# A change to a kernel

A Trainium2 kernel in raw Bass. Each change is traced through the code before it is run; then its result is given, and at the end why.

## The inputs

From the reference program:

~~~python
D_MODEL = 1024
BATCH = 1
SEQ = 256
DEPTH = 1
HEAD_DIM = 64
MIX_WIDTH = D_MODEL
A_WIDTH = D_MODEL // 4
A_HEADS = A_WIDTH // HEAD_DIM
A_DK = HEAD_DIM
A_DV = HEAD_DIM
B_WIDTH = D_MODEL // 2
B_BLOCKS = B_WIDTH // HEAD_DIM
B_CONV = 4
LRU_C = 8.0
C_WIDTH = MIX_WIDTH - A_WIDTH - B_WIDTH
C_HEADS = C_WIDTH // HEAD_DIM
C_DV = HEAD_DIM
C_DK = C_DV // 2
C_GATE_RANK = 16
C_GATE_NORM = 16.0
CHUNK = 64
D_FF = 2688
FFN_CONV = 3
EPS = 1e-6
F_FLOOR = 1e-20
IN_SIZES = (A_HEADS * A_DK, A_HEADS * A_DK, A_HEADS * A_DV, A_HEADS * A_DV,
            B_WIDTH, B_WIDTH,
            C_HEADS * C_DK, C_HEADS * C_DK, C_WIDTH, C_WIDTH, C_GATE_RANK)
IN_SPLITS = tuple(int(s) for s in np.cumsum(IN_SIZES)[:-1])
IN_COLS = int(sum(IN_SIZES))
DEPTH_2 = 2
BLK = 128
GRID_W = 64
WIN_HEADS = 4
WIN_KV_HEADS = 2
WINDOW = 128
MLA_HEADS = 4
MLA_Q_RANK = 256
MLA_KV_RANK = 128
MLA_NOPE = 64
MLA_ROPE = 32
MLA_V = 64
AX_HEADS = 4
AX_KV_HEADS = 2
DIFF_HEADS = 4
DIFF_QK = 32
def setup_inputs(seed=0):
    out = dict(first_inputs(seed))
    for name, value in second_inputs(seed + 1).items():
        if name != "x":
            out[name + "_2"] = value
    return out
def setup_inputs(seed=0):
    import zlib
    import numpy as np
    out = dict(_drawn_inputs(seed))
    spreads = {}
    factors = {'hgrn_norm': 3.765,
     'rg_b_a': 8.0,
     'rg_b_x': 4.866,
     'gla_b_gate': 4.128,
     'gla_norm': 3.719,
     'win_sink_2': 8.0,
     'mla_q_norm_2': 8.0,
     'mla_kv_norm_2': 8.0,
     'ax_q_norm_2': 8.0,
     'ax_k_norm_2': 8.0,
     'diff_subln_2': 8.0}
    for name, (base, spread) in spreads.items():
        noise = np.random.default_rng([zlib.crc32(name.encode()), seed]).standard_normal(out[name].shape)
        drawn = base * np.exp(spread * noise) if base else spread * noise
        out[name] = jnp.asarray(drawn.astype(out[name].dtype))
    for name, factor in factors.items():
        out[name] = (out[name] * factor).astype(out[name].dtype)
    return out
~~~

## The kernel

This version passes the check below. Parts that the changes do not touch are left out, as marked.

~~~python
from contextlib import ExitStack
import numpy as np
import concourse.bass as bass
from concourse import mybir
from concourse.alu_op_type import AluOpType as ALU
F32 = mybir.dt.float32
BF16 = mybir.dt.bfloat16
I32 = mybir.dt.int32
F32R = mybir.dt.float32r
ACT = mybir.ActivationFunctionType
X = mybir.AxisListType.X
P = 128
S = 256
M = S // P
D = 1024
KD = D // P
HALF = 512
# ... lines 18 to 35 left out
WIN_Q, WIN_K, WIN_V = 0, 256, 384
MLA_Q, MLA_KV, MLA_KR = 512, 768, 896
AX_Q, AX_K, AX_V = 928, 1184, 1312
DF_Q, DF_K, DF_V = 1440, 1696, 1952
NOPE, ROPE = 64, 32
DFF2 = 2816
FT2 = DFF2 // P
# ... lines 43 to 53 stand in the diff
FFN_FIRST = [sum(FFN_TILES[:f]) for f in range(len(FFN_TILES))]
TAIL = 4
RING = 4
DOWN_LAG = (2, 1)
T_ORDER = [A_Q, A_F, C_Q, B_X, B_X + 256, B_G, B_G + 256]
TOK_ORDER = [A_I, A_G, C_V, C_G]
CHUNKS = ([("t", 0, j) for j in range(len(T_ORDER))] + [("tok", 0, j) for j in range(len(TOK_ORDER))]
          + [("out", 0, j) for j in range(4)] + [("ffn", 0, j) for j in range(FT1)])
for _l in range(LAYERS):
    CHUNKS += [("ffn", 1 + 2 * _l, j) for j in range(FT2)]
    CHUNKS += [("in2", _l, j) for j in range(len(IN2_CHUNKS))] + [("out2", _l, j) for j in range(4)]
    CHUNKS += [("ffn", 2 + 2 * _l, j) for j in range(FT2)]
CHUNK_NO = {c: i for i, c in enumerate(CHUNKS)}
# ... lines 67 to 69 left out
PAR_AT = {name: sum(n for _, n in PARS[:i]) for i, (name, _) in enumerate(PARS)}
N_PAR = sum(n for _, n in PARS)
GAINS = [("ax_q_norm_2", 64), ("ax_k_norm_2", 64), ("diff_subln_2", 64), ("win_sink_2", 4), ("lam", 128), ("init", 2)]
KINDS = ["win", "ax", "dif", "mla"]
SLOTS = [(kind, m, pr) for kind in KINDS for m in range(M) for pr in range(4 if kind == "dif" else 2)]
UNITS = [(kind, m, pr) for kind in KINDS for m in range(M) for pr in range(2)]
SLOTS_OF = [[v for v in range(len(SLOTS)) if SLOTS[v][:2] == (kind, m) and (SLOTS[v][2] // 2 if kind == "dif" else SLOTS[v][2]) == pr]
# ... lines 77 to 87 left out
OUT_PAIRS = {"out": ((2, 4), (0, 6)), "out2": ((0, 4), (2, 6))}
PROB_RING = 4
# ... lines 90 to 122 left out
        self.sem, self.n, self.at, self.counted = sem, 0, {}, False
    def one(self, event=None, by=1):
        self.n += by
        self.at[event] = self.n
        return by
# ... lines 128 to 134 left out
def program(nc, A, C, out):
    ctx = ExitStack()
    with ctx:
        def sb(name, shape, dt=F32):
            return ctx.enter_context(nc.sbuf_tensor(name, shape, dt))
        bank = [ctx.enter_context(nc.psum_tensor(f"bank{i}", [P, HALF], F32)) for i in range(8)]
# ... lines 141 to 154 left out
        wt_high, wt_low_v, wt_low_p = signal("weights_high"), signal("weights_low_vector"), signal("weights_low_pool")
        dn_high, dn_low = signal("down_high"), signal("down_low")
        t_done, tok_done = signal("feature_product_done"), signal("token_product_done")
# ... lines 158 to 163 left out
        x_added, var_done, dev_done, scale_done = (signal(n) for n in ("x_added", "variance_done", "deviation_done", "scale_done"))
        normed_a, normed_v = signal("normed_scalar"), signal("normed_vector")
        h_turned = signal("h_transposed")
        h_high, h_low = signal("h_high"), signal("h_low")
# ... lines 168 to 195 left out
        st_gu = [sb(f"st_gu{i}", [P, KD * WCOLS]) for i in range(2)]
        hi_gu = [sb(f"hi_gu{i}", [P, KD * WCOLS], F32R) for i in range(2)]
        lo_gu = [sb(f"lo_gu{i}", [P, KD * WCOLS], F32R) for i in range(2)]
        st_dn = [sb(f"st_dn{i}", [P, D]) for i in range(2)]
        x = sb("x", [P, M, D])
        n = sb("n", [P, M, D])
        xT = sb("xT", [P, KD, 2, S], F32R)
        xTh, xTl = xT[:, :, 0, :], xT[:, :, 1, :]
        at_down = -(-nc.sbuf_base // 32) * 32
        hi_out3 = sb("hi_out3", [P, KD * WCOLS], F32R)
        lo_out3 = sb("lo_out3", [P, KD * WCOLS], F32R)
        at_proj = -(-nc.sbuf_base // 32) * 32
        proj = sb("proj", [P, M, IN2])
        def over(name, width, offset):
            return nc.alloc_sbuf_tensor_at(name, [P, width], F32R, offset=offset)
        hi_out2, lo_out2 = over("hi_out2", KD * WCOLS, at_proj), over("lo_out2", KD * WCOLS, at_proj + 4 * KD * WCOLS)
        hi_dn = [over(f"hi_dn{i}", D, (at_down, at_proj)[i // 2] + 4 * D * (i % 2)) for i in range(RING)]
        lo_dn = [over(f"lo_dn{i}", D, (at_down, at_proj)[i // 2] + 4 * (KD * WCOLS + D * (i % 2))) for i in range(RING)]
# ... lines 214 to 219 left out
        zeros = sb("zeros", [P, HALF], BF16)
# ... lines 221 to 224 left out
        gb = sb("gb", [P, 2, D])
# ... lines 226 to 231 left out
        gbo = sb("gbo", [P, M, D])
# ... lines 233 to 256 left out
        def all_partitions(ap1d, width):
            return ap1d.rearrange("(a n) -> a n", a=1).to_broadcast([P, width])
        c = Carve()
        o_tok = n
        ig = proj[:, :, 0:D]
# ... lines 262 to 265 left out
        ks = c(2, 3, S)
        zf = ks[:, 0, 0:2, :]
# ... lines 268 to 272 left out
        sil = n[:, :, HALF:D]
        spl, lb, oml, lbt = c(4), c(2), c(2), c(2)
        lr, wup = c(S), c(P)
        xpv = proj[:, :, D:D + 2 * (S + 4)].rearrange("p m (b s) -> p m b s", b=2)
# ... lines 277 to 280 left out
        wab = [t_[:, :, :].rearrange("p a b -> p (a b)").rearrange("p (b j) -> p b j", b=4) for t_ in (nonlin, act32)]
# ... lines 282 to 306 left out
        gains = c2(sum(width for _, width in GAINS))
        hq = c2(M, 16)
        hr = hq[:, :, 8:16]
        SCALE_A, SCALE_B, SCALE_C, SCALE_D = HD ** -0.5, (NOPE + ROPE) ** -0.5, HD ** -0.5, 32 ** -0.5
        gv, at = {}, 0
        for name, width in GAINS:
            gv[name] = gains[:, at:at + width]
            at += width
        lr_st, lr_hi, lr_lo = (t_[:, 0:KD * LR_RANK] for t_ in (st_dn[0], hi_dn[0], lo_dn[0]))
        wuq3 = st_dn[0][:, 0:768].rearrange("p (k n) -> p k n", k=2)
        wukv2 = st_dn[1][:, 0:HALF]
# ... lines 318 to 321 left out
        v_of = {"win": (proj, PWIN_V), "mla": (n, 768), "ax": (proj, PAX_V), "dif": (proj, PDF_V)}
# ... lines 323 to 325 left out
        def pair_smalls(v):
            at = v % PROB_RING
            return [small[:, 4 + PROB_RING * w + at:4 + PROB_RING * w + at + 2, 0:2] for w in range(4)]
        def prob_bank(u):
            return bank[7 if UNITS[u][0] == "mla" else 3]
# ... lines 331 to 341 stand in the diff
        low_by_pool = {CHUNK_NO["t", 0, 0]} | {CHUNK_NO["out2", l, 1] for l in range(LAYERS)}
        def outside_ring(c):
            kind, _, j = CHUNKS[c]
            return kind in ("out", "out2") and j >= 2 or kind == "in2" and j == 2
        def third_place(c):
            return CHUNKS[c][0] != "in2" and CHUNKS[c][2] == 2
        def high_of(c):
# ... lines 349 to 366 stand in the diff
            if heads is None:
                return [tuple(split_view(t_, c) for t_ in tensors)]
            staged = tensors[0][:, :].rearrange("p (k a b d) -> p b k a d", k=KD, a=heads, b=2)
            kept = [t_[:, :].rearrange("p (k b a d) -> p b k a d", k=KD, a=heads, b=2) for t_ in tensors[1:]]
            return [(staged[:, b], *(t_[:, b] for t_ in kept)) for b in range(2)]
# ... lines 372 to 378 stand in the diff
                return IN2_CHUNKS[j]
            return [({"t": T_ORDER, "tok": TOK_ORDER}[kind][j], width_of(c))]
        def half_source(c, i):
            kind, st, j = CHUNKS[c]
            w = A["w_out"][0] if kind == "out" else A["w_out_2"][st]
            b0 = OUT_PAIRS[kind][j // 2][i]
            return w[b0 * P:(b0 + 2) * P, (j % 2) * HALF:(j % 2 + 1) * HALF].rearrange("(k p) n -> p k n", p=P)
        def pair_source(c, w):
            _, f, j = CHUNKS[c]
# ... lines 388 to 401 left out
        def wait_low(eng, c):
            s = wt_low_p if c in low_by_pool else wt_low_v
            eng.wait_ge(s.sem, s[c])
# ... lines 405 to 415 left out
        def wait_used(eng, c):
            kind, st, j = CHUNKS[c]
            if kind == "ffn":
                eng.wait_ge(up_done.sem, up_done[tile_no(st, j)])
            elif kind == "t" or kind == "in2" and j in FEATURES2:
                eng.wait_ge(t_done.sem, t_done[c, 1 if width_of(c) == WCOLS else 0])
            else:
                eng.wait_ge(tok_done.sem, tok_done[c, 0 if kind == "out2" and j == 0 else 1])
        def hT_quad(t_, m, q):
            return t_[:, 4 * q:4 * q + 4, m * P:(m + 1) * P]
        NORMS = [(1.0, EPS1, False, None), (1.0, EPS1, False, ("out", 0)), (1.0, EPS1, False, ("ffn", 0))]
        for l in range(LAYERS):
            for st in (("ffn", 1 + 2 * l), ("out2", l), ("ffn", 2 + 2 * l)):
# ... lines 429 to 438 left out
        def wait_summed(eng, i, m, h):
# ... lines 440 to 442 left out
            else:
                eng.wait_ge(tok_done.sem, tok_done[CHUNK_NO[kind, st, 2 + h], m])
        def sync_program(sp):
            def load_cols(c):
# ... lines 447 to 449 left out
                if CHUNKS[c][0] in ("out", "out2"):
                    for i in range(2):
                        sp.dma_start(cols_view(st_gu[c % 2], c)[:, 2 * i:2 * i + 2, :], half_source(c, i)).then_inc(ld.sem, ld.dma(c if i else None))
                    return
                for c0, width in pieces_of(c):
                    sp.dma_start(cols_view(st_gu[c % 2], c)[:, :, at:at + width], cols_source(c, c0, width)).then_inc(
                        ld.sem, ld.dma(c if at + width == width_of(c) else None))
                    at += width
# ... lines 458 to 474 left out
            def norm_rows(i):
                sp.wait_ge(normed_v.sem, normed_v[i - 1, 1, 1])
                if i == 2:
                    sp.dma_start(gb[:, 0, :], all_partitions(A["norm_final"], D)).then_inc(norm_rows_loaded.sem, norm_rows_loaded.dma(i))
                else:
                    for w, name in enumerate(("ln_g_2", "ln_b_2")):
                        sp.dma_start(gb[:, w, :], all_partitions(A[name][(i - 3) // 3, (i - 3) % 3], D)).then_inc(
# ... lines 482 to 538 left out
            sp.dma_start(gb[:, 0, :], all_partitions(A["norm_ffn"][0], D)).then_inc(norm_rows_loaded.sem, norm_rows_loaded.dma(1))
            ffn_first_loads(0)
            sp.wait_ge(h_low.sem, h_low[1, 1, 1])
            ffn_loads(0)
            for l in range(LAYERS):
                ffn_first_loads(1 + 2 * l)
                ffn_loads(1 + 2 * l)
                for j in range(len(IN2_CHUNKS)):
# ... lines 547 to 551 left out
                for j in range(2):
                    load_cols(CHUNK_NO["out2", l, j])
                norm_rows(4 + 3 * l)
                for j in range(2, 4):
                    load_cols(CHUNK_NO["out2", l, j])
                ffn_first_loads(2 + 2 * l)
                if l + 1 < LAYERS:
                    sp.wait_ge(h_low.sem, h_low[("mix", l), 1, 1])
                    layer_vectors(l + 1)
                ffn_loads(2 + 2 * l)
            for m in range(M):
                for h in range(2):
                    sp.wait_ge(normed_v.sem, normed_v[LAST, m, h])
                    sp.dma_start(out[0, m * P:(m + 1) * P, h * HALF:(h + 1) * HALF], x[:, m, h * HALF:(h + 1) * HALF]).then_inc(
                        stored.sem, stored.dma((m, h)))
            sp.wait_ge(stored.sem, stored[1, 1])
        def pool_program(pool):
            def weights_low(c):
                pool.wait_ge(wt_high.sem, wt_high[c])
                for staged, high, low in split_views([st_gu[c % 2], high_of(c), low_of(c)], c):
# ... lines 572 to 579 left out
            def k_factors(lev):
# ... lines 581 to 588 left out
                pool.tensor_tensor(ks[:, z], gk, e3, ALU.mult).then_inc(k_decayed.sem, k_decayed.one(lev))
# ... lines 590 to 594 left out
            def axial_gains(l, m):
                axh = proj[:, m, PAX_Q:PAX_Q + 384].rearrange("p (h d) -> p h d", d=HD)
# ... lines 597 to 623 left out
            def key_rotation(l, m):
# ... lines 625 to 628 left out
                pool.tensor_copy(mkk[:, m, :, 64:96], bc(proj[:, m, PKR:PKR + 32], 1, 4)).then_inc(own_p.sem, own_p.one())
# ... lines 630 to 647 left out
        def tensor_program(pe):
# ... lines 649 to 659 left out
            def fill(b, count):
                for _ in range(count):
                    pe.matmul(bank[b][:, :], zeros[:, 0:P], zeros[:, :], start=True, stop=True, skip_group_check=True)
            def wait_h(event, m, k):
                if k % 4 == 0:
                    pe.wait_ge(h_low.sem, h_low[event, m, k // 4])
# ... lines 666 to 676 left out
            def t_block(c, z, b, first=False):
                hv, lv = (t_[c % 2][:, :].rearrange("p (k n) -> p k n", k=KD)[:, :, z * P:(z + 1) * P] for t_ in (hi_gu, lo_gu))
                if first:
                    pe.wait_ge(wt_high.sem, wt_high[c])
                    for k in range(KD):
                        if k % 2 == 0:
                            pe.wait_ge(h_high.sem, h_high[0, k // 2])
                        pe.matmul(bank[b][:, 0:S], hv[:, k, :], xTh[:, k, :], start=k == 0, stop=False)
                    for k in range(KD):
                        if k % 2 == 0:
                            pe.wait_ge(h_low.sem, h_low[0, k // 2])
# ... lines 688 to 696 left out
            def token_half(c, m, o, event=None):
                hv, lv = cols_view(high_of(c), c), cols_view(low_of(c), c)
                ms_ = slice(m * P, (m + 1) * P)
                wait_low(pe, c)
                for k in range(KD):
                    if event is not None:
                        wait_h(event, m, k)
                    i = mm3(o, (xTh[:, k, ms_], xTl[:, k, ms_]), (hv[:, k, :], lv[:, k, :]), k == 0, k == KD - 1)
                i.then_inc(tok_done.sem, tok_done.one((c, m)))
            def token_chunk(c, out_of):
                for m in range(M):
                    token_half(c, m, out_of(m))
            def gate_up(f, j, event=None):
                g, c = tile_no(f, j), CHUNK_NO["ffn", f, j]
                gate, up = bank[4 + g % 2], bank[6 + g % 2]
                hv, lv = pair_view(high_of(c), c), pair_view(low_of(c), c)
                wait_low(pe, c)
                for w, b, done in ((0, gate, gate_done), (1, up, up_done)):
                    for k in range(KD):
# ... lines 716 to 718 left out
                        pe.matmul(b[:, :], hv[:, w, k, :], xT[:, k, :, :].rearrange("p a b -> p (a b)"), start=k == 0, stop=k == KD - 1,
                                  skip_group_check=True)
                    for k in range(KD):
                        i = pe.matmul(b[:, 0:S], lv[:, w, k, :], xTh[:, k, :], start=False, stop=k == KD - 1, skip_group_check=True)
# ... lines 723 to 729 left out
            def gate_up_tokens(f, j, m, event=None, turned=None):
                g, c = tile_no(f, j), CHUNK_NO["ffn", f, j]
                o = bank[(4, 6)[m] + g % 2][:, 0:S].rearrange("p (w n) -> p w n", w=2)
                hv, lv = pair_view(high_of(c), c), pair_view(low_of(c), c)
                ts = slice(m * P, (m + 1) * P)
                wait_low(pe, c)
                for k in range(KD):
# ... lines 737 to 740 left out
                    i = mm3(o, (xTh[:, k, ts], xTl[:, k, ts]), (hv[:, :, k, :], lv[:, :, k, :]), k == 0, k == KD - 1)
                done = tok_gate_up if m == 0 else up_done
                i.then_inc(done.sem, done.one(g))
            def down(f, j, m):
# ... lines 745 to 749 left out
                for h in range(2):
                    hs, ts = slice(h * HALF, (h + 1) * HALF), slice(m * P, (m + 1) * P)
                    i = mm3(bank[2 * m + h][:, :], (actTh[:, t, ts], actTl[:, t, ts]), (hi_dn[t][:, hs], lo_dn[t][:, hs]),
# ... lines 753 to 757 left out
            def ffn(f, i, src):
                tail = range(FFN_TILES[f] - TAIL, FFN_TILES[f])
                turn(src, i, 0)
                idle = 6 + tile_no(f, 0) % 2
                fill(idle, 4)
                if f == 0:
                    fill(idle, 6)
                    turn(src, i, 1)
                    fill(idle, 5)
                else:
                    gate_up_tokens(f, 0, 0, i)
                    gate_up_tokens(f, 1, 0)
                    fill(idle, 1)
                    turn(src, i, 1)
                    fill(idle, 4)
# ... lines 773 to 790 left out
            fill(2, 5)
# ... lines 792 to 806 left out
            for k in range(KD):
                ks_ = slice(k * LR_RANK, (k + 1) * LR_RANK)
                i = mm3(bank[6][0:LR_RANK, 0:S], (lr_hi[:, ks_], lr_lo[:, ks_]), (xTh[:, k, :], xTl[:, k, :]), k == 0, k == KD - 1)
# ... lines 810 to 814 left out
            def chunk(j):
# ... lines 816 to 824 left out
                else:
# ... lines 826 to 831 left out
                    token_chunk(c, lambda m: bank[6 + m][:, 0:WCOLS])
            def slot_of(b, r, pr):
                return (2 * pr + b, r * P) if b < 2 else (2 + b, pr * P)
            def scores(lev, pr, kt, qt, narrow=(False, True)):
                qq, kk = (gq, gk) if lev == 0 else (qs[:, lev % 2], ks[:, lev % 2])
                for b, r in ((0, 0), (1, 0), (0, 1), (1, 1), (0, 2), (2, 0), (1, 2), (3, 0)):
# ... lines 838 to 840 left out
                    bk, c0 = slot_of(b, r, pr)
                    i = pe.matmul(bank[bk][:, c0:c0 + P], kk[base:base + rws, blk, kt * P:(kt + 1) * P],
# ... lines 843 to 845 left out
            def outputs(m, part, vt):
                if part == 1:
                    pe.matmul(bank[6 + m][:, :], zeros[:, 0:P], zeros[:, :], start=True, stop=False, skip_group_check=True)
                for b in range(4):
                    for r, (head, _, _, _) in enumerate(BANK_HEADS[b]):
                        v0 = (head * HD) if head < 4 else 512 + (head - 4) * HD
                        i = pe.matmul(bank[6 + m][:, head * HD:(head + 1) * HD], scoreT[:, part, BANK_SLOT[b] + r, :], ig[:, vt, v0:v0 + HD],
                                      start=(part == 0), stop=(part != 1), skip_group_check=True)
                i.then_inc(o_done.sem, o_done.one((m, part)))
# ... lines 855 to 865 left out
            for lev in range(LEV_N):
# ... lines 867 to 874 left out
                else:
                    pe.wait_ge(tok_copied_a.sem, tok_copied_a[10, 1])
                    fill(7, 4)
                    pe.wait_ge(selected.sem, selected[lev - 1, 1, 0])
                    scores(lev, 0, 0, 1, (False,))
                    fill(7, 3)
# ... lines 881 to 890 left out
            def out_part(m, h, q):
                cn = CHUNK_NO["out", 0, 2 * q + h]
                hv, lv = cols_view(high_of(cn), cn), cols_view(low_of(cn), cn)
                ts = slice(m * P, (m + 1) * P)
                wait_low(pe, cn)
                for kk, k in enumerate(((2, 3, 4, 5), (0, 1, 6, 7))[q]):
                    i = mm3(bank[2 * m + h][:, :], (xTh[:, k, ts], xTl[:, k, ts]), (hv[:, kk, :], lv[:, kk, :]), q == 0 and kk == 0, q == 1 and kk == 3,
                            skip_group_check=True)
                i.then_inc(tok_done.sem, tok_done.one((cn, m)))
            fill(5, 4)
# ... lines 901 to 910 left out
            out_part(*early[3], 0)
            pe.wait_ge(mix_low.sem, mix_low[3])
            for m in range(M):
                for h in range(2):
                    out_part(m, h, 1)
# ... lines 916 to 931 stand in the diff
                    cn = CHUNK_NO["in2", l, c]
                    if c == 2:
                        pe.wait_ge(h_low.sem, h_low[i, 1, z])
                    else:
                        wait_projected(pe, l, c - 1, z)
                    if c not in FEATURES2:
                        token_half(cn, z, bank[6 + z][:, 0:width_of(cn)])
                        return
                    hv, lv = cols_view(high_of(cn), cn), cols_view(low_of(cn), cn)
                    wait_low(pe, cn)
                    for k in range(KD):
                        p = mm3(bank[6 + z][:, 0:S], (hv[:, k, z * P:(z + 1) * P], lv[:, k, z * P:(z + 1) * P]), (xTh[:, k, :], xTl[:, k, :]), k == 0, k == KD - 1)
                    p.then_inc(t_done.sem, t_done.one((cn, z)))
                def axial_turn(w):
                    if w == 0:
                        pe.wait_ge(h_low.sem, h_low[i, 0, 1])
                        pe.wait_ge(rotated.sem, rotated["ax", l, 1])
                    else:
# ... lines 950 to 956 stand in the diff
                    pe.wait_ge(qk_copied.sem, qk_copied[l, "ax", 1])
                    wait_projected(pe, l, 3, 1)
                    wait_projected(pe, l, 5, 1)
                    for m in range(M):
                        for b in range(2):
# ... lines 962 to 964 left out
                def up_projection(m, w):
# ... lines 966 to 972 left out
                    ts = slice(m * P, (m + 1) * P)
                    if w == 0:
                        for b in range(2):
                            t = pe.matmul(bank[5][:, 0:384], cT[:, b, ts], wuq3[:, b, :], start=(b == 0), stop=(b == 1))
                    else:
                        t = pe.matmul(bank[5][:, :], cT[:, 2, ts], wukv2, start=True, stop=True)
                    t.then_inc(up_proj.sem, up_proj.one((l, m, w)))
                def latent_turn(w, p0):
# ... lines 981 to 985 left out
                    src = (mq, mkk)[w]
                    for z in range(2):
                        for m in range(M):
                            t = pe.transpose(bank[5][0:96, (2 * z + m) * P:(2 * z + m + 1) * P], src[:, m, p0 + z, :], ident[:, :])
                    t.then_inc(qk_turned.sem, qk_turned.one((l, "mla", w, p0)))
                def logits(v0):
                    for v in (v0, v0 + 1):
                        if BANK_BEFORE[v] is not None:
                            pe.wait_ge(exp_ok.sem, exp_ok[l, BANK_BEFORE[v]])
                        elif LOGIT_BANK[v] == 6:
# ... lines 996 to 1002 stand in the diff
                            wait_projected(pe, l, c, z)
                    if v0 == FIRST_SLOT["dif"]:
                        for c, z in ((6, 0), (6, 1), (7, 0), (7, 1)):
                            wait_projected(pe, l, c, z)
                    if v0 == FIRST_SLOT["ax"]:
# ... lines 1008 to 1010 left out
                    kind, m, _ = SLOTS[v0]
                    ts = slice(m * P, (m + 1) * P)
# ... lines 1013 to 1019 left out
                    for z in range(2):
                        for v in (v0, v0 + 1):
                            pr = SLOTS[v][2]
                            if kind == "mla":
                                q_, k_ = mlaq[0:96, 2 * pr + z, ts], mlak[0:96, 2 * pr + z, :]
                            elif kind == "dif":
                                rows_ = slice(32 * pr, 32 * pr + 32)
                                q_, k_ = difq[rows_, z, ts], difk[rows_, z, :]
                            else:
                                rows_ = slice(64 * pr, 64 * pr + 64)
                                q_, k_ = (winq, axq)[kind == "ax"][rows_, z, ts], (wink, axk)[kind == "ax"][rows_, :]
# ... lines 1031 to 1033 left out
                def probabilities(u):
                    kind, _, _ = UNITS[u]
# ... lines 1036 to 1041 left out
                    elif u == FIRST_UNIT["mla"]:
                        pe.wait_ge(h_low.sem, h_low[("mix", l), 1, 0])
                    else:
                        pe.wait_ge(prob_copied.sem, prob_copied[l, u - 1])
                    for b in range(2 * M):
                        if kind == "dif":
                            src = pb[:, SLOTS_OF[u][b // M] % PROB_RING, (b % M) * P:(b % M + 1) * P]
                        else:
                            src = pb[:, SLOTS_OF[u][0] % PROB_RING, b * P:(b + 1) * P]
                        t = pe.transpose(prob_bank(u)[:, b * P:(b + 1) * P], src, ident[:, :])
                    t.then_inc(prob_turned.sem, prob_turned.one((l, u)))
                def weighted(u):
                    kind, m, pr = UNITS[u]
                    pe.wait_ge(prob_copied.sem, prob_copied[l, u])
                    if u == 0:
                        pe.wait_ge(h_low.sem, h_low[i, 0, 0])
# ... lines 1058 to 1072 left out
                def turn_mix(m, q):
                    if q == 0:
# ... lines 1075 to 1077 left out
                        else:
                            pe.wait_ge(h_low.sem, h_low[("mix", l), 0, 0])
# ... lines 1080 to 1086 left out
                def out_part(m, h, q, blocks=range(KD // 2)):
                    cn = CHUNK_NO["out2", l, 2 * q + h]
                    hv, lv = cols_view(high_of(cn), cn), cols_view(low_of(cn), cn)
                    ts = slice(m * P, (m + 1) * P)
                    wait_low(pe, cn)
                    pe.wait_ge(h_low.sem, h_low[("mix", l), m, q])
                    for kk in blocks:
                        k = 4 * q + kk
                        p = mm3(bank[2 * m + h][:, :], (xTh[:, k, ts], xTl[:, k, ts]), (hv[:, kk, :], lv[:, kk, :]), k == 0, k == KD - 1, skip_group_check=True)
                    if blocks[-1] == KD // 2 - 1:
                        p.then_inc(tok_done.sem, tok_done.one((cn, m)))
# ... lines 1098 to 1147 left out
        def scalar_program(act):
            def weights_high(c):
# ... lines 1150 to 1153 left out
                for staged, high in split_views([st_gu[c % 2], high_of(c)], c):
                    i = act.activation(high, staged, ACT.Copy)
                i.then_inc(wt_high.sem, wt_high.one(c))
# ... lines 1157 to 1161 left out
            def turned_high(event, m, quads=(0, 1)):
                for q in quads:
                    act.wait_ge(h_turned.sem, h_turned[event, m, q])
                    act.activation(hT_quad(xTh, m, q), turn_bank(event, m, q)[:, :].rearrange("p (a b) -> p a b", a=4), ACT.Copy).then_inc(
                        h_high.sem, h_high.one((event, m, q)))
            def first_norm():
                for m in range(M):
# ... lines 1169 to 1172 left out
                    for q in ((0, 1) if m == 0 else (1,)):
                        qs_ = slice(q * HALF, (q + 1) * HALF)
# ... lines 1175 to 1180 left out
                for j in range(KD // 2):
                    act.wait_ge(h_turned.sem, h_turned[0, j])
                    for z in range(2):
                        i = act.activation(xTh[:, 2 * j + z, :], bank[4 + j][:, z * S:(z + 1) * S], ACT.Copy, scale=col("norm_mix", 2 * j + z))
                    i.then_inc(h_high.sem, h_high.one((0, j)))
            def deviation(i, m):
                for h in range(2):
                    act.wait_ge(x_added.sem, x_added[i, m, h])
                    junk, xs = (act32, nonlin)[h][:, :, :].rearrange("p a b -> p (a b)"), x[:, m, h * HALF:(h + 1) * HALF]
# ... lines 1190 to 1196 left out
                act.activation(sd[:, m:m + 1], ms[:, m:m + 1], ACT.Sqrt, scale=1.0 / D).then_inc(dev_done.sem, dev_done.one((i, m)))
# ... lines 1198 to 1221 left out
            def first_downs(f):
                if f % 2 == 0:
                    last = CHUNK_NO["out" if f == 0 else "out2", 0 if f == 0 else (f - 2) // 2, 3]
                    act.wait_ge(tok_done.sem, tok_done[last, 1])
                for j in range(2):
                    down_weights_high(tile_no(f, j))
            def ffn(f):
# ... lines 1229 to 1250 left out
                for j in range(by_tokens, tiles):
# ... lines 1252 to 1265 left out
                    follows = CHUNK_NO["ffn", f, j] + 2 < len(CHUNKS)
# ... lines 1267 to 1322 left out
            def half_chunk(j, z):
# ... lines 1324 to 1329 left out
                else:
                    act.wait_ge(tok_done.sem, tok_done[c, z])
                    act.activation(ig[:, z, (j - 4) * 256:(j - 3) * 256], bank[6 + z][:, 0:WCOLS], ACT.Copy).then_inc(
# ... lines 1333 to 1337 left out
            def lru_gates(g):
                dst, bias = ((ra, "rg_b_a"), (gi, "rg_b_x"))[g]
                for pair in range(2):
                    act.wait_ge(lru_gated.sem, lru_gated[g, pair])
                    for b in (2 * pair, 2 * pair + 1):
                        i = act.activation(dst[:, b, :], bank[6 + pair][:, (b % 2) * S:(b % 2 + 1) * S], ACT.Sigmoid, bias=col(bias, b))
                    i.then_inc(lru_gate_ok.sem, lru_gate_ok.one((g, pair)))
            def head_squares(m, part, sq):
                act.wait_ge(o_done.sem, o_done[m, part])
# ... lines 1347 to 1349 left out
                act.activation(sq[:, 0:HALF], bank[6 + m][:, :], ACT.Square).then_inc(heads_squared.sem, heads_squared.one(m))
# ... lines 1351 to 1398 left out
            act.wait_ge(tok_done.sem, tok_done[10, 1])
            act.activation(xTh[:, 2:6, :], gi, ACT.Copy).then_inc(lru_high.sem, lru_high.one(0))
# ... lines 1401 to 1407 left out
            for j, dst in enumerate((0, 1, 6, 7)):
                act.wait_ge(heads_turned.sem, heads_turned[j])
                act.activation(xTh[:, dst, :], bank[4 + j][:, 0:S], ACT.Copy, scale=head_gain(j)).then_inc(heads_high.sem, heads_high.one(j))
            weights_high(CHUNK_NO["out", 0, 3])
            act.preload_act_table(ACT.Sqrt)
            norm_behind_out(1, 0)
            first_downs(0)
            ffn(0)
# ... lines 1416 to 1422 stand in the diff
                        dst, src = copied_views(b, l, c, z)
                        p = act.activation(dst, src, ACT.Copy)
                    elif c == 5 or c == 3:
                        at = z if c == 5 else 2
                        act.activation(cT[:, at, :], b[:, 0:S], ACT.Copy, scale=lat_gain[:, at:at + 1])
                        p = act.activation(sqT[:, at, :], b[:, 0:S], ACT.Square)
                    else:
                        dst, scale = {2: (winq, SCALE_A), 6: (difq, SCALE_D), 7: (difk, 1.0)}[c]
                        p = act.activation(dst[:, z, :], b[:, 0:S], ACT.Copy, scale=scale)
                    p.then_inc(proj_a.sem, proj_a.one((l, c, z)))
                def exponentials(v):
                    kind, m, pr = SLOTS[v]
                    nm, sm, _, ex = slot_smalls(v)
# ... lines 1436 to 1442 left out
                        for z in range(2):
                            p = act.activation(ex[:, z:z + 1], nm[:, z:z + 1], ACT.Exp, bias=gv["win_sink_2"][:, 2 * pr + z:2 * pr + z + 1])
                    p.then_inc(exp_ok.sem, exp_ok.one((l, v)))
                def probabilities(u):
                    act.wait_ge(prob_turned.sem, prob_turned[l, u])
# ... lines 1448 to 1454 stand in the diff
                act.activation(hr[:, :, 2:8], hr[:, :, 2:8], ACT.Sqrt).then_inc(axial_dev.sem, axial_dev.one(l))
                weights_high(CHUNK_NO["in2", l, 4])
                project(2, 1)
                act.wait_ge(lam_sum.sem, lam_sum[l])
                act.activation(lexp, lsum, ACT.Exp).then_inc(lam_exp.sem, lam_exp.one(l))
                project(3, 1)
                weights_high(CHUNK_NO["in2", l, 5])
                exponentials(0)
                project(4, 1)
                weights_high(CHUNK_NO["in2", l, 6])
                split_after = {1: ("in2", l, 7), 3: ("in2", l, 8), 5: ("out2", l, 0), 7: ("out2", l, 1), 12: ("out2", l, 2), 13: ("out2", l, 3)}
                units = len(UNITS)
                for s in range(units):
# ... lines 1468 to 1472 left out
                    if s < len(BESIDE) and by_scalar(*BESIDE[s]):
                        project(*BESIDE[s])
# ... lines 1475 to 1505 left out
        def vector_program(dve):
            def weights_low(c):
                if c in low_by_pool:
                    return
                dve.wait_ge(wt_high.sem, wt_high[c])
                for staged, high, low in split_views([st_gu[c % 2], high_of(c), low_of(c)], c):
# ... lines 1512 to 1519 left out
            def turned_low(event, m, quads=(0, 1)):
                for q in quads:
                    dve.wait_ge(h_high.sem, h_high[event, m, q])
                    dve.tensor_tensor(hT_quad(xTl, m, q), turn_bank(event, m, q)[:, :].rearrange("p (a b) -> p a b", a=4),
                                      hT_quad(xTh, m, q).bitcast(F32), ALU.subtract).then_inc(h_low.sem, h_low.one((event, m, q)))
            def add(i, m, h):
                xs = x[:, m, h * HALF:(h + 1) * HALF]
                wait_summed(dve, i, m, h)
                dve.scalar_tensor_tensor(out=xs, in0=xs, scalar=NORMS[i][0], in1=bank[2 * m + h][:, :], op0=ALU.mult, op1=ALU.add,
                                         accum_out=row_sum[:, m, h:h + 1]).then_inc(x_added.sem, x_added.one((i, m, h)))
            def centre(i, m):
                dve.wait_ge(x_added.sem, x_added[i, m, 1])
                if NORMS[i][2]:
                    dve.tensor_scalar(minus_mean[:, m:m + 1], row_sum[:, m, 0:1], row_sum[:, m, 1:2], -1.0 / D, ALU.add, ALU.mult).then_inc(
                        mean_done.sem, mean_done.one((i, m)))
            def statistics(i, m, h):
                dve.bn_stats(stats[:, m, h, :], x[:, m, h * HALF:(h + 1) * HALF]).then_inc(own_v.sem, own_v.one())
            def variance(i, m):
                one = slice(m, m + 1)
# ... lines 1539 to 1545 left out
                else:
                    dve.wait_ge(squares_summed.sem, squares_summed[i, m])
                    k = dve.tensor_scalar(ms[:, one], square_sum[:, m, 0:1], square_sum[:, m, 1:2], NORMS[i][1] * D, ALU.add, ALU.add)
                k.then_inc(var_done.sem, var_done.one((i, m)))
            def normalize(i, m):
                one = slice(m, m + 1)
                halves = [(h, slice(h * HALF, (h + 1) * HALF)) for h in range(2)]
# ... lines 1553 to 1605 left out
            def first_norm():
                def scales(m):
                    one = slice(m, m + 1)
# ... lines 1609 to 1621 left out
                dve.tensor_scalar(n[:, 1, 0:HALF], x[:, 1, 0:HALF], rs[:, 1:2], None, ALU.mult).then_inc(normed_v.sem, normed_v.one((0, 1, 0)))
                for j in range(KD // 2):
                    dve.wait_ge(h_high.sem, h_high[0, j])
                    for z in range(2):
                        zs = slice(z * S, (z + 1) * S)
                        i = dve.scalar_tensor_tensor(out=xTl[:, 2 * j + z, :], in0=bank[4 + j][:, zs], scalar=col("norm_mix", 2 * j + z), in1=xTh[:, 2 * j + z, :].bitcast(F32),
                                                     op0=ALU.mult, op1=ALU.subtract)
                    i.then_inc(h_low.sem, h_low.one((0, j)))
# ... lines 1630 to 1632 left out
            def ffn(f):
                tiles = FFN_TILES[f]
                by_tokens = BY_TOKENS if f else 0
                def product_tokens(j, m):
                    g, ts = tile_no(f, j), slice(m * P, (m + 1) * P)
                    dve.wait_ge(nonlin_done.sem, nonlin_done[g, m])
                    dve.scalar_tensor_tensor(out=act32[:, g % 2, ts], in0=nonlin[:, g % 2, ts], scalar=0.5, in1=bank[(4, 6)[m] + g % 2][:, P:2 * P],
# ... lines 1640 to 1657 left out
                for j in range(by_tokens, tiles):
# ... lines 1659 to 1678 left out
                    follows = CHUNK_NO["ffn", f, j] + 2 < len(CHUNKS)
# ... lines 1680 to 1747 left out
            def factors(lev, src, dst, done):
# ... lines 1749 to 1751 left out
                dve.tensor_tensor(dst[:, lev % 2], src, e3, ALU.mult).then_inc(done.sem, done.one(lev))
# ... lines 1753 to 1778 left out
            def head_sums(m, sq):
                dve.wait_ge(heads_squared.sem, heads_squared[m])
                dve.tensor_reduce(hsum[:, m, :], sq[:, 0:HALF].rearrange("p (h d) -> p h d", d=HD), X, ALU.add).then_inc(own_v.sem, own_v.one())
            def gated(m):
                dve.wait_ge(gate_silu.sem, gate_silu[m])
                dve.wait_ge(heads_squared.sem, heads_squared[m])
                dve.tensor_tensor(o_tok[:, m, 0:HALF], bank[6 + m][:, :], sil[:, m, :], ALU.mult).then_inc(own_v.sem, own_v.one())
            decays(1)
            for lev in range(LEV_N - 1):
# ... lines 1788 to 1792 left out
                if lev == 0:
                    factors(1, gq, qs, q_decayed)
                    factors(1, gk, ks, k_decayed)
# ... lines 1796 to 1823 left out
            dve.tensor_tensor(xTl[:, 2:6, :], gi, xTh[:, 2:6, :].bitcast(F32), ALU.subtract).then_inc(mix_low.sem, mix_low.one("lru"))
# ... lines 1825 to 1834 left out
            for m in range(M):
                o3 = o_tok[:, m, 0:HALF].rearrange("p (h d) -> p h d", d=HD)
                dve.tensor_tensor(o3, o3, bc(hrs[:, m, :], 2, HD), ALU.mult).then_inc(heads_ok.sem, heads_ok.one(m))
            weights_low(CHUNK_NO["out", 0, 2])
            for j, dst in enumerate((0, 1, 6, 7)):
                dve.wait_ge(heads_high.sem, heads_high[j])
                dve.scalar_tensor_tensor(out=xTl[:, dst, :], in0=bank[4 + j][:, 0:S], scalar=head_gain(j), in1=xTh[:, dst, :].bitcast(F32),
                                         op0=ALU.mult, op1=ALU.subtract).then_inc(mix_low.sem, mix_low.one(j))
            weights_low(CHUNK_NO["out", 0, 3])
            norm_behind_out(1, 0)
            first_downs(0)
            ffn(0)
# ... lines 1847 to 1853 stand in the diff
                        p = dve.tensor_copy(*copied_views(b, l, c, z))
                    elif c == 3:
                        p = dve.tensor_copy(wink, b[:, 0:S])
                    else:
                        dst, scale = {2: (winq, SCALE_A), 6: (difq, SCALE_D), 7: (difk, 1.0)}[c]
                        p = dve.tensor_scalar(dst[:, z, :], b[:, 0:S], scale, None, ALU.mult)
                    p.then_inc(proj_v.sem, proj_v.one((l, c, z)))
                def axial_squares(m):
                    axh = proj[:, m, PAX_Q:PAX_Q + 384]
# ... lines 1863 to 1888 left out
                def reciprocals(u):
# ... lines 1890 to 1894 left out
                    if kind == "dif":
                        _, sm, rr, ratio = pair_smalls(first)
# ... lines 1897 to 1907 left out
                    _, sm, rr, ex = slot_smalls(first)
# ... lines 1909 to 1921 left out
                def turned_copy(event, dst, width, scale):
                    dve.wait_ge(qk_turned.sem, qk_turned[event])
                    p, b = dst.shape[0], bank[5][0:dst.shape[0], 0:width]
                    if len(dst.shape) == 3:
                        b = b.rearrange("p (a b) -> p a b", a=2)
                    dve.tensor_scalar(dst, b, scale, None, ALU.mult).then_inc(qk_copied.sem, qk_copied.one(event))
# ... lines 1928 to 1938 left out
                def subln():
# ... lines 1940 to 1942 left out
                    dve.tensor_scalar(hq[:, :, 0:4], hq[:, :, 0:4], gv["init"][:, 1:2], None, ALU.mult).then_inc(own_v.sem, own_v.one())
                    own()
                    for m in range(M):
                        d3 = om[m][:, 768:1024].rearrange("p (h d) -> p h d", d=HD)
                        dve.tensor_tensor(d3, d3, bc(hq[:, m, 0:4], 2, HD), ALU.mult).then_inc(own_v.sem, own_v.one())
                        own()
# ... lines 1949 to 1960 stand in the diff
                weights_low(CHUNK_NO["in2", l, 3])
                dve.wait_ge(axial_dev.sem, axial_dev[l])
                dve.reciprocal(hr[:, :, 2:8], hr[:, :, 2:8]).then_inc(axial_ok.sem, axial_ok.one(l))
                project(2, 0)
                weights_low(CHUNK_NO["in2", l, 4])
                lambda_and_sink()
                project(3, 0)
                maxima(0)
                weights_low(CHUNK_NO["in2", l, 5])
                project(4, 0)
                maxima(1)
                reciprocals(0)
                split_after = {0: ("in2", l, 6), 2: ("in2", l, 7), 4: ("in2", l, 8), 6: ("out2", l, 0), 12: ("out2", l, 2), 13: ("out2", l, 3)}
                units = len(UNITS)
                for s in range(units + 1):
# ... lines 1976 to 1988 left out
                    if s < len(BESIDE) and not by_scalar(*BESIDE[s]):
                        project(*BESIDE[s])
# ... lines 1991 to 2039 left out
def kernel(**inputs):
# ... lines 2041 to 2052 left out
    out = nc.dram_tensor("out", (1, S, D), F32, kind="ExternalOutput").ap()
# ... lines 2054 to 2056 left out
~~~

## The check

Each version is built for the chip and then run in the instruction-level simulator with its race detector on. The run must end, and the outputs must be finite and agree with the reference within bounds. A version can fail by a data race, a semaphore race, a deadlock, NaN or inf, wrong values, a read of memory that it has not written, or a refusal by the build. The simulator fills memory that was never written with NaN and refuses most reads of bytes that still belong to an earlier tile. The race detector takes semaphore waits and drains, with what follows from them, as order. Queue order serves between TensorE's matmuls and transposes, except in the row-tile case below; on another engine it does not order a compute instruction's write after an earlier compute instruction's read, whatever the distance. It also counts as data races, when nothing orders them, two engines on one PSUM bank and 32-partition quadrant, reads included; two matmuls from different row tiles of one tiling mode into one bank and quadrant; and two Pool instructions in which different Q7 cores both read or both write the same 16 partitions, the cores being counted from each operand's start partition. A wait on an engine's compute instruction covers its earlier compute instructions. Most reads of SBUF or PSUM bytes last written under another tensor's name are refused, padding included.

## Change 1, to the kernel above

~~~diff
--- before.py
+++ after.py
@@ -43,11 +43,12 @@
 EPS2 = 1e-5
 ALPHA = float((2 * LAYERS) ** 0.25)
 WCOLS = 256
-IN2_CHUNKS = [[(AX_Q, 256)], [(AX_K, 128), (MLA_KR, 32)], [(WIN_Q, 256)], [(WIN_K, 128), (MLA_KV, 128)],
+IN2_CHUNKS = [[(MLA_KR, 416)], [(MLA_KR, 416)], [(WIN_Q, 256)], [(WIN_K, 128), (MLA_KV, 128)],
               [(WIN_V, 128), (AX_V, 128)], [(MLA_Q, 256)], [(DF_Q, 256)], [(DF_K, 256)], [(DF_V, 256)]]
 FEATURES2 = (2, 3, 5, 6, 7)
-TOKENS2 = {4: 0, 0: 256, 1: 512, 8: 672}
-PWIN_V, PAX_V, PAX_Q, PAX_K, PKR, PDF_V = 0, 128, 256, 512, 640, 672
+HALF_ROWS2 = (0, 1)
+TOKENS2 = {4: 0, 1: 256, 8: 672}
+PWIN_V, PAX_V, PKR, PAX_Q, PAX_K, PDF_V = 0, 128, 256, 288, 544, 672
 BESIDE = [(c, z) for c in range(5, len(IN2_CHUNKS)) for z in range(2)]
 FFN_TILES = [FT1] + [FT2] * (2 * LAYERS)
 BY_TOKENS = 2
@@ -331,11 +332,8 @@
         def by_scalar(c, z):
             return z == 1 or c == 5
         def copied_views(b, l, c, m):
-            dst, src = proj[:, m, TOKENS2[c]:TOKENS2[c] + width_of(CHUNK_NO["in2", l, c])], b[:, 0:width_of(CHUNK_NO["in2", l, c])]
-            if c == 0:
-                dst = dst.rearrange("p (b a d) -> p b a d", b=2, a=2)
-                src = src.rearrange("p (a b d) -> p b a d", a=2, b=2)
-            return dst, src
+            width = width_of(CHUNK_NO["in2", l, c])
+            return proj[:, m, TOKENS2[c]:TOKENS2[c] + width], b[:, 0:width]
         def wait_projected(eng, l, c, z):
             s = proj_a if by_scalar(c, z) else proj_v
             eng.wait_ge(s.sem, s[l, c, z])
@@ -349,18 +347,21 @@
             return (hi_out2 if third_place(c) else hi_out3) if outside_ring(c) else hi_gu[c % 2]
         def low_of(c):
             return (lo_out2 if third_place(c) else lo_out3) if outside_ring(c) else lo_gu[c % 2]
+        def by_half_rows(c):
+            kind, _, j = CHUNKS[c]
+            return kind in ("out", "out2") or kind == "in2" and j in HALF_ROWS2
         def width_of(c):
             kind, st, j = CHUNKS[c]
             if kind == "in2":
                 return sum(width for _, width in IN2_CHUNKS[j])
             return HALF if kind in ("out", "out2") else WCOLS
         def cols_view(t_, c):
-            k = KD // 2 if CHUNKS[c][0] in ("out", "out2") else KD
+            k = KD // 2 if by_half_rows(c) else KD
             return t_[:, :].rearrange("p (k n) -> p k n", k=k)[:, :, 0:width_of(c)]
         def pair_view(t_, c):
             return t_[:, :].rearrange("p (w k n) -> p w k n", w=2, k=KD)
         def split_view(t_, c):
-            return t_[:, :] if width_of(c) >= WCOLS else cols_view(t_, c)
+            return t_[:, :] if width_of(c) in (WCOLS, HALF) else cols_view(t_, c)
         def split_views(tensors, c):
             kind, _, j = CHUNKS[c]
             heads = {2: 2, 6: 4, 7: 4}.get(j) if kind == "in2" else None
@@ -372,7 +373,8 @@
         def cols_source(c, c0, width):
             kind, st, j = CHUNKS[c]
             w = {"t": A["w_in"][0], "tok": A["w_in"][0], "in2": A["w_in_2"][st]}[kind]
-            return w[:, c0:c0 + width].rearrange("(k p) n -> p k n", p=P)
+            rows_ = slice(j * (KD // 2) * P, (j + 1) * (KD // 2) * P) if by_half_rows(c) else slice(0, D)
+            return w[rows_, c0:c0 + width].rearrange("(k p) n -> p k n", p=P)
         def pieces_of(c):
             kind, st, j = CHUNKS[c]
             if kind == "in2":
@@ -916,16 +918,31 @@
             ffn(0, 1, n)
             def first_projections(l):
                 i = 3 + 3 * l
-                c = CHUNK_NO["in2", l, 0]
+                def part(j, m):
+                    c = CHUNK_NO["in2", l, j]
+                    hv, lv = cols_view(high_of(c), c), cols_view(low_of(c), c)
+                    o, ts = bank[m][:, 0:width_of(c)], slice(m * P, (m + 1) * P)
+                    ks = range(j * KD // 2, (j + 1) * KD // 2)
+                    pe.wait_ge(wt_high.sem, wt_high[c])
+                    pe.wait_ge(h_high.sem, h_high[i, m, j])
+                    for k in ks:
+                        pe.matmul(o, xTh[:, k, ts], hv[:, k - ks[0], :], start=k == 0, stop=False)
+                    pe.wait_ge(h_low.sem, h_low[i, m, j])
+                    for k in ks:
+                        pe.matmul(o, xTl[:, k, ts], hv[:, k - ks[0], :], start=False, stop=False)
+                    wait_low(pe, c)
+                    for k in ks:
+                        p = pe.matmul(o, xTh[:, k, ts], lv[:, k - ks[0], :], start=False, stop=k == KD - 1)
+                    p.then_inc(tok_done.sem, tok_done.one((c, m)))
                 turn(x, i, 0)
-                fill(7, 4)
-                token_half(c, 0, bank[0][:, 0:WCOLS], i)
-                fill(7, 3)
+                fill(7, 1)
+                for j in HALF_ROWS2:
+                    part(j, 0)
+                fill(7, 1)
                 turn(x, i, 1)
-                pe.wait_ge(x_added.sem, x_added[i, 1, 0])
-                token_half(c + 1, 0, bank[2][:, 0:width_of(c + 1)])
-                token_half(c, 1, bank[1][:, 0:WCOLS], i)
-                token_half(c + 1, 1, bank[3][:, 0:width_of(c + 1)])
+                fill(7, 1)
+                for j in HALF_ROWS2:
+                    part(j, 1)
             def mixers(l):
                 i = 3 + 3 * l
                 def half(c, z):
@@ -950,7 +967,8 @@
                         pe.wait_ge(qk_copied.sem, qk_copied[l, "ax", 0])
                     for b in range(2 - w):
                         for m in range(M):
-                            src = proj[:, m, PAX_Q + b * P:PAX_Q + (b + 1) * P] if w == 0 else proj[:, m, PAX_K:PAX_K + P]
+                            heads = proj[:, m, PAX_Q:PAX_Q + WCOLS].rearrange("p (a b d) -> p b a d", a=2, b=2)
+                            src = heads[:, b] if w == 0 else proj[:, m, PAX_K:PAX_K + P]
                             t = pe.transpose(bank[5][:, (2 * b + m) * P:(2 * b + m + 1) * P], src, ident[:, :])
                     t.then_inc(qk_turned.sem, qk_turned.one((l, "ax", w)))
                 def latent_sums():
@@ -996,7 +1014,7 @@
                             wait_projected(pe, l, 8, 0)
                         else:
                             wait_projected(pe, l, 1, 0)
-                            wait_projected(pe, l, 0, 1)
+                            wait_projected(pe, l, 1, 1)
                     if v0 == FIRST_SLOT["win"]:
                         pe.wait_ge(slopes_ok.sem, slopes_ok["all"])
                         for c, z in ((2, 0), (2, 1), (3, 0)):
@@ -1416,7 +1434,7 @@
             norm(2)
             def mixers(l):
                 def project(c, z):
-                    cn, b = CHUNK_NO["in2", l, c], (bank[(0, 2)[c] + z] if c < 2 else bank[6 + z])
+                    cn, b = CHUNK_NO["in2", l, c], (bank[z] if c == 1 else bank[6 + z])
                     done = t_done if c in FEATURES2 else tok_done
                     act.wait_ge(done.sem, done[cn, z])
                     if c not in FEATURES2:
@@ -1448,7 +1466,6 @@
                     if u >= 2:
                         act.wait_ge(weighed.sem, weighed[l, u - 2])
                     act.activation(ptb[:, u % 2, :], prob_bank(u)[:, :], ACT.Copy).then_inc(prob_copied.sem, prob_copied.one((l, u)))
-                project(0, 1)
                 project(1, 1)
                 weights_high(CHUNK_NO["in2", l, 3])
                 act.wait_ge(axial_var.sem, axial_var[l])
@@ -1847,7 +1864,7 @@
             norm(2)
             def mixers(l):
                 def project(c, z):
-                    cn, b = CHUNK_NO["in2", l, c], (bank[(0, 2)[c] + z] if c < 2 else bank[6 + z])
+                    cn, b = CHUNK_NO["in2", l, c], (bank[z] if c == 1 else bank[6 + z])
                     done = t_done if c in FEATURES2 else tok_done
                     dve.wait_ge(done.sem, done[cn, z])
                     if c not in FEATURES2:
@@ -1949,12 +1966,9 @@
                         p = dve.tensor_tensor(d3, d3, bc(gv["diff_subln_2"], 1, 4), ALU.mult)
                     p.then_inc(sub_ok.sem, sub_ok.one(l))
                 weights_low(CHUNK_NO["in2", l, 2])
-                project(0, 0)
                 project(1, 0)
-                wait_projected(dve, l, 0, 0)
                 wait_projected(dve, l, 1, 0)
                 axial_squares(0)
-                wait_projected(dve, l, 0, 1)
                 wait_projected(dve, l, 1, 1)
                 axial_squares(1)
                 dve.tensor_scalar(hr[:, :, 2:8], hq[:, :, 2:8], 1.0 / HD, EPS2, ALU.mult, ALU.add).then_inc(axial_var.sem, axial_var.one(l))
~~~

### Trace

1. The diff, in order.
 - `IN2_CHUNKS` 0 and 1 become `(MLA_KR, 416)`. `HALF_ROWS2` is new, and `TOKENS2` and the `P*` offsets in `proj` move.
 - `copied_views` loses its head permutation.
 - `by_half_rows`, `cols_view` and `split_view` change the views of `st_gu`, `hi_gu` and `lo_gu`.
 - `cols_source` picks 512 rows of `w_in_2`.
 - `first_projections` has a new `part(j, m)` that accumulates in bank m, and its `fill(7, ...)` calls change in count and place.
 - `axial_turn` reads permuted heads, and `logits` waits on (1,1).
 - Scalar and vector `project` use bank z for chunk 1. The chunk 0 projections and waits go.

2. Columns. MLA_KR = 896 and 896+416 = 1312, so the piece holds KR 896..927, AX_Q 928..1183 and AX_K 1184..1311. It is copied to `proj` at 256, which gives PKR = 256, PAX_Q = 288, PAX_K = 544 and an end at 672 = PDF_V. Every offset matches, and `PAX_Q:PAX_Q + 384` stays contiguous.

3. Staging. `by_half_rows` gives k = 4, so 2048 columns become [4, 512] cut to 416. The source for j=0 is rows 0..511 and for j=1 rows 512..1023, as [128, 4, 416]. Could the split read the unwritten columns 416..511? `width_of(c) in (WCOLS, HALF)` is false for 416, so `cols_view` is used and the padding is never touched. Under the old `>=` it would have been. This closes.

4. Accumulation. `part(0, 0)` runs k=0..3 with `start=k == 0`. Its later passes have start False, and its last pass has `stop=k == KD - 1` False at k=3. `part(1, 0)` runs k=4..7 with start False and stops at k=7. Its weight index is `k - ks[0]` = 0..3, which is right. Both write bank 0 with width 416 ≤ 512. Token block 1 does the same in bank 1. No other matmul with start enters banks 0 or 1 in between, since the fills name bank 7. The terms are hi·hi, lo·hi and hi·lo, as in a three-product scheme.

5. Operand waits in `part`. High weights wait on `wt_high[c]`, xTh on `h_high[i, m, j]`, xTl on `h_low[i, m, j]` and low weights on `wait_low`. Quad j covers k=4j..4j+3, which is exactly `ks`. This closes.

6. Banks 0 and 1 before their new first writes. They held down products for m=0, h=0 and 1, read by `add(i, 0, h)`. Token block 0 cannot be normalized and turned before both adds, and `h_high[i,0,0]` follows from that. The removed `x_added[i, 1, 0]` wait guarded bank 2, which is no longer written here.

7. `tok_done` order. It was (0,0), (1,0), (0,1), (1,1), and the four `part` calls give the same order. `project(1, z)` waits for (chunk 1, z), which comes after the whole sum of bank z. `wait_used` for chunk 0 takes (chunk 0, 1), which covers all PE reads of that slot. This closes.

8. Heads. Formerly `proj` held (b a d) order, and now it holds (a b d). `axial_turn` takes `heads[:, b]`, that is [P, 2, 64], the same 128 columns as before. Gains and norms are per head over 64 columns. The pool's rotation lines are partly left out and cannot be checked. `axial_squares` now waits on (1, 0) and (1, 1) only, which cover all 416 columns.

9. The fills. The old order was turn 0, `fill(7, 4)`, product, `fill(7, 3)`, turn 1, products. No fill followed turn 1. The new order is turn 0, `fill(7, 1)`, two parts, `fill(7, 1)`, `turn(x, i, 1)`, `fill(7, 1)`, two parts. The third fill is in a new place. Is bank 7 still holding something then?

10. The body of `turn_bank` is left out, so the printed waits must identify the banks for event i = 3+3l.
 - Not bank 0 for m=1, because the old code kept chunk 0's sum there across turn 1.
 - Not bank 2, because the old code wrote it after turn 1 behind only an `x_added` wait.
 - `half` for c == 2 waits `h_low[i, 1, z]` before its first write of `bank[6 + z]`.
 - `axial_turn(0)` waits `h_low[i, 0, 1]` before its first write of bank 5.
 - `weighted(0)` waits `h_low[i, 0, 0]` before its first work.
 These waits fit turned quads at 4+2m+q: m=0 in banks 4 and 5, m=1 in banks 6 and 7. The PE had already met these waits for operands, so a wait per z on quad z makes sense as a bank guard.

11. In `ffn`, `fill(idle, 4)` also follows turn 1, with idle 6 or 7. That is another event, whose products need banks 4..7 at once (`gate_up_tokens` fills 4 and 5 before turn 1), so the data of its turn 1 likely lies elsewhere. It does not contradict step 10.

12. Running the third fill with bank 7 = (i, 1, 1). `turn(x, i, 1)` transposes four blocks into bank 7 and raises `h_turned[i, 1, 1]`. Next on PE comes `pe.matmul(bank[7][:, :], zeros..., start=True, stop=True)`, with no wait. It rewrites all 512 columns with zeros. Scalar's `turned_high` waits only on `h_turned`, then reads bank 7. Vector's `turned_low` reads it again after `h_high`. Nothing makes the fill wait for either reader: the first PE wait on that quad is `h_high[i, 1, 1]` inside `part(1, 1)`, after the fill. The Trainium skill's PSUM page says a TensorE write and another engine's read of one bank and quadrant at once is a collision, and that reads must be guarded by bank. The pair is unordered on every schedule.

13. The second fill, before turn 1, is followed by transposes into the same bank on PE, in program order. The first, after turn 0, touches neither bank 4 nor 5. Both are harmless.

14. Weighing. The weight views, accumulation, semaphore counts and `proj` layout hold. The fill after `turn(x, i, 1)` is unordered with the scalar and vector reads of bank 7. It would also zero a quad of the normalized state, but the detector meets the unordered access first. The one unseen support is `turn_bank`, inferred from four separate waits. The forecast is a data race on bank 7.

Verdict before the run: it fails with a data race (chance of passing: 14 in 100).

### Result

The version was refused by the build.

~~~text
AssertionError: matmul: the stationary operand (lhsT) lowers to [[4416, 128], [128, 2], [1, 64]], which must be a [K, M] pattern with exactly one free dimension (got 3 dims including the partition dim); slice or rearrange lhsT so its free dims merge (the compiler back end: "RHS AP can only have one free dimension")
  line 2044, in program: tensor_program(nc.tensor if counted else Rehearsal())
  line 1164, in tensor_program: mixers(l)
  line 1138, in mixers: axial_turn(s)
  line 972, in axial_turn: t = pe.transpose(bank[5][:, (2 * b + m) * P:(2 * b + m + 1) * P], src, ident[:, :])
~~~

## Trying a fix

The build refuses `src` as the stationary operand of `pe.transpose`. Its pattern `[[4416, 128], [128, 2], [1, 64]]` is 128 partitions, then two heads 128 columns apart, then 64 columns: `heads[:, b]`, which the change put into `axial_turn`. Step 8 counted the right 128 columns but not the free dimensions. Formerly `copied_views` stored heads 0, 2, 1, 3, so each pair was one run. A repair can make each pair contiguous again. Ordering the load pieces does so before the product and keeps one 416-wide sum and one plain copy; permuting in `copied_views` would need separate copies. No other printed transpose takes such a slice. Separately, as step 12 argues, the fill after `turn(x, i, 1)` likely overwrites turned data in bank 7. Bank 1 is idle there, its old sum read before `h_low[i, 0, 0]`.

~~~diff
--- before.py
+++ after.py
@@ -44,5 +44,6 @@
 ALPHA = float((2 * LAYERS) ** 0.25)
 WCOLS = 256
-IN2_CHUNKS = [[(MLA_KR, 416)], [(MLA_KR, 416)], [(WIN_Q, 256)], [(WIN_K, 128), (MLA_KV, 128)],
+AX_PIECES = [(MLA_KR, 96), (AX_Q + 128, 64), (AX_Q + 64, 64), (AX_Q + 192, 192)]
+IN2_CHUNKS = [AX_PIECES, AX_PIECES, [(WIN_Q, 256)], [(WIN_K, 128), (MLA_KV, 128)],
               [(WIN_V, 128), (AX_V, 128)], [(MLA_Q, 256)], [(DF_Q, 256)], [(DF_K, 256)], [(DF_V, 256)]]
 FEATURES2 = (2, 3, 5, 6, 7)
@@ -941,5 +942,5 @@
                 fill(7, 1)
                 turn(x, i, 1)
-                fill(7, 1)
+                fill(1, 1)
                 for j in HALF_ROWS2:
                     part(j, 1)
@@ -968,6 +969,5 @@
                     for b in range(2 - w):
                         for m in range(M):
-                            heads = proj[:, m, PAX_Q:PAX_Q + WCOLS].rearrange("p (a b d) -> p b a d", a=2, b=2)
-                            src = heads[:, b] if w == 0 else proj[:, m, PAX_K:PAX_K + P]
+                            src = proj[:, m, PAX_Q + b * P:PAX_Q + (b + 1) * P] if w == 0 else proj[:, m, PAX_K:PAX_K + P]
                             t = pe.transpose(bank[5][:, (2 * b + m) * P:(2 * b + m + 1) * P], src, ident[:, :])
                     t.then_inc(qk_turned.sem, qk_turned.one((l, "ax", w)))
~~~

The pieces add up to 96+64+64+192 = 416 and place heads 0, 2, 1, 3 between KR and AX_K, so `PAX_Q + b * P` is one run of 128 columns and the build should accept it. `load_cols` already takes several pieces and names only the last count. Bank 1 is restarted by `part(0, 1)`. The risks are the extra increments on `ld`, the unprinted `turn_bank`, and a second fault in left-out Pool lines, since the build stopped early. Chance of passing: 77 in 100.

The patched version passed the check.

The run confirms that the build accepts the restored slice and that the patched version passes the check; it was not run on a chip. The patch cures the refusal. It gives up the one-piece load: each of the two 416-column chunks now takes four DMAs, while the product and the copy stay whole. Moving the last fill to bank 1 rests on the left-out `turn_bank` and normalization lines, and no run tested that hunk alone.

## Why change 1 failed

A transpose passes its data as the stationary operand, and the builder allows that operand one free dimension. The rule comes from the message. That the data is the stationary operand agrees with the Trainium skill's TensorE page, which gives a matmul as `lhsT.T @ rhs` and a transpose as `out = in.T @ identity`. Before the change, the copy into `proj` had already put the paired heads side by side, so the transpose took a contiguous slice. The assertion fires before any simulation.

On a chip. The build refuses this version, so no program exists and nothing reaches a chip.

The trace in hindsight. Step 8 stopped short. It rightly checked which values `heads[:, b]` delivers, and not whether the pattern is a legal stationary operand. The printed `rearrange` alone shows that its two free dims cannot merge. Operands with several free dims do stand elsewhere, such as `hv[:, :, k, :]` in `gate_up_tokens`, but those are passed on the moving side, so they do not license this one.

Steps 9 to 12 named a second fault, the `fill(7, 1)` after `turn(x, i, 1)`. The build stopped before any simulation, and the patched version moved that fill to bank 1, so no run tested it in bank 7. The printed waits make bank 7 the likely place of the turned quad (1, 1), and the race likely, not proven. Step 14 forecast only that race, which is not the failure that was reported, and called `turn_bank` the one unseen support. The legality of the transpose's operand was unchecked too, and a build refusal comes before any race.

To carry over. When a layout permutation moves from a copy into a transpose's source view, write out that view's step and count pairs and check that its free dims merge into one, since the transposed data is the stationary operand.
